# Renumbering of source groups and destination blocks: edge loads, sort key, node tables and output store

A Trainium2 kernel in Tile, reviewed for correctness before it was run.

## The reference

~~~python
import numpy as np
def setup_inputs():
    num_nodes, in_features, out_features = 4096, 64, 64
    num_edges = 50000
    n_heads = 4
    return {
        "x": np.random.randn(num_nodes, in_features).astype(np.float32),
        "edge_index": np.random.randint(0, num_nodes, (2, num_edges)).astype(np.int32),
        "weight": np.random.randn(n_heads, in_features, out_features).astype(np.float32) * 0.02,
        "att_src": np.random.randn(n_heads, out_features).astype(np.float32) * 0.02,
        "att_dst": np.random.randn(n_heads, out_features).astype(np.float32) * 0.02,
    }
def reference(x: np.ndarray, edge_index: np.ndarray, weight: np.ndarray,
              att_src: np.ndarray, att_dst: np.ndarray) -> np.ndarray:
    num_nodes, in_features = x.shape
    n_heads, _, out_features = weight.shape
    x_proj = np.zeros((n_heads, num_nodes, out_features), dtype=np.float32)
    for h in range(n_heads):
        x_proj[h] = x @ weight[h]
    src_nodes = edge_index[0]
    dst_nodes = edge_index[1]
    num_edges = len(src_nodes)
    edge_scores = np.zeros((n_heads, num_edges), dtype=np.float32)
    for h in range(n_heads):
        src_att = np.sum(x_proj[h, src_nodes] * att_src[h], axis=-1)
        dst_att = np.sum(x_proj[h, dst_nodes] * att_dst[h], axis=-1)
        edge_scores[h] = src_att + dst_att
    edge_scores = np.where(edge_scores > 0, edge_scores, 0.2 * edge_scores)
    output = np.zeros((n_heads, num_nodes, out_features), dtype=np.float32)
    for h in range(n_heads):
        for i in range(num_edges):
            dst = dst_nodes[i]
            src = src_nodes[i]
            output[h, dst] += np.exp(edge_scores[h, i]) * x_proj[h, src]
    for h in range(n_heads):
        for dst in range(num_nodes):
            edges_to_dst = np.where(dst_nodes == dst)[0]
            if len(edges_to_dst) > 0:
                total = np.sum(np.exp(edge_scores[h, edges_to_dst]))
                output[h, dst] /= (total + 1e-8)
    return output.transpose(1, 0, 2).reshape(num_nodes, -1).astype(np.float32)
import numpy as _np_drawn
_drawn = setup_inputs
def setup_inputs():
    _np_drawn.random.seed(189195722)
    return _drawn()
~~~

## The kernel before

This version passed the check below.

Parts that the change does not touch are left out, as marked.

~~~python
import dataclasses
from contextlib import ExitStack
import numpy as np
import concourse.bass as bass
import concourse.tile as tile
from concourse import mybir
from concourse._compat import with_exitstack
from concourse.masks import make_identity
P = 128
ALPHA = 0.2
F32 = mybir.dt.float32
BF16 = mybir.dt.bfloat16
I32 = mybir.dt.int32
OP = mybir.AluOpType
ACTF = mybir.ActivationFunctionType
AX = mybir.AxisListType.X
PSUM = bass.MemoryType.PSUM
L = 512
RUN = 8
NR = P // RUN
RL = RUN * L
RUN1 = 4
SETS = RUN // RUN1 * 2
W1 = L // SETS
W2 = 128
BD = 128
FINE = 2
SOON = 13
WARM = 26
EARLY = 12
REST = 2
LATER = 34
KPAD = float(1 << 24)
LOW = 80
HIGH = 24
BLOCK = 1 << 15
HALF = 1 << 14
FIELD = ~0x7F80
def av(a, off, *dims):
    return dataclasses.replace(a, offset=a.offset + off, ap=[list(a.ap[0])] + [list(d) for d in dims])
@with_exitstack
def kernel_body(ctx: ExitStack, tc: tile.TileContext, x: bass.AP, edge_index: bass.AP,
                         weight: bass.AP, att_src: bass.AP, att_dst: bass.AP, out: bass.AP):
    nc = tc.nc
    V, S, G, T = nc.vector, nc.scalar, nc.gpsimd, nc.tensor
    N, Din = x.shape
    H, _, Dout = weight.shape
    E = edge_index.shape[1]
    NB = N // P
    ND = -(-N // BD)
    NI = -(-ND // 8)
    SG = N // NR
    C = H * Dout
    CW = C + H
    XC = Din + H
    assert (N, Din, H, Dout) == (4096, 64, 4, 64)
    E0, rem = divmod(E, P)
    EL = E0 + (rem > 0)
    assert EL <= L
    t64 = edge_index.tensor
    ei = dataclasses.replace(t64, shape=[t64.shape[0], t64.shape[1], 2], dtype=I32).ap()
    skey1 = nc.dram_tensor("gat_sorted1", (1, P * L + W1), F32).ap()
    skey2 = nc.dram_tensor("gat_sorted2", (1, P * L + W2), I32).ap()
    bin_dram = nc.dram_tensor("gat_bins", (8 * NI, NR, 2, W2), BF16).ap()
    cst = ctx.enter_context(tc.tile_pool(name="cst", bufs=1))
    order = ExitStack()
    order.enter_context(tc.manual_schedule())
    eS = cst.tile([P, EL, 2], I32)
    eD = cst.tile([P, EL, 2], I32)
    EH = EL // 2
    for e in (slice(0, EH), slice(EH, E0)):
        for t, k, eng in ((eS, 0, nc.sync), (eD, 1, nc.scalar)):
            eng.dma_start(out=t[:, e, :], in_=ei[k, 0:P * E0, :].rearrange("(p e) c -> p e c", p=P)[:, e, :])
    if rem:
        r0 = rem // 32 * 32
        V.memset(eS[r0:P, E0, :], N)
        V.memset(eD[r0:P, E0, :], 0)
        for t, k, eng in ((eS, 0, nc.sync), (eD, 1, nc.scalar)):
            eng.dma_start(out=t[0:rem, E0, :], in_=ei[k, P * E0:E, :])
    pidx = cst.tile([P, 1], I32)
    G.iota(pidx[:], pattern=[[1, 1]], base=0, channel_multiplier=1)
    io = cst.tile([P, P], I32)
    G.iota(io[:], pattern=[[1, P]], base=0, channel_multiplier=0)
    ident = cst.tile([P, P], F32)
    make_identity(nc, ident[:])
    def bits(name, shift, mask):
        i = cst.tile([P, 1], I32, name=f"{name}_i")
        f = cst.tile([P, 1], F32, name=f"{name}_f")
        V.tensor_scalar(out=i[:], in0=pidx[:], scalar1=shift, scalar2=mask, op0=OP.logical_shift_right,
                        op1=OP.bitwise_and)
        G.tensor_copy(out=f[:], in_=i[:])
        return f
    sj = []
    for j in range(3):
        f = bits(f"b{j}", j, 1)
        G.tensor_scalar(out=f[:], in0=f[:], scalar1=-2.0, scalar2=1.0, op0=OP.mult, op1=OP.add)
        sj.append(f)
    sig4 = cst.tile([P, 1], F32)
    G.tensor_tensor(out=sig4[:], in0=sj[0][:], in1=sj[1][:], op=OP.mult)
    sig8 = cst.tile([P, 1], F32)
    G.tensor_tensor(out=sig8[:], in0=sig4[:], in1=sj[2][:], op=OP.mult)
    ioF = cst.tile([P, P], F32)
    V.tensor_copy(out=ioF[:], in_=io[:])
    nb1 = cst.tile([P, NR + 1], F32)
    V.tensor_scalar(out=nb1[:], in0=ioF[:, 0:NR + 1], scalar1=-float(SG), scalar2=0.5, op0=OP.mult, op1=OP.add)
    p8 = bits("p8", 3, 15)
    p4 = bits("p4", 2, 31)
    p16 = bits("p16", 4, 7)
    pm16 = bits("pm16", 0, 15)
    pm8 = bits("pm8", 0, 7)
    assert BD * SG == BLOCK and N * SG == BLOCK * ND
    upper = -float(BLOCK * ND - 1) / 2
    mid = cst.tile([P, 2], F32)
    V.memset(mid[:, 0:1], 0.5 - N // 2)
    V.memset(mid[:, 1:2], upper)
    eps = cst.tile([P, 1], F32)
    G.memset(eps[:], 1e-8)
    ones = cst.tile([P, 1], F32)
    G.memset(ones[:], 1.0)
    goff = cst.tile([P, 1], F32)
    G.tensor_scalar(out=goff[:], in0=p8[:], scalar1=-float(SG * N), scalar2=None, op0=OP.mult)
    nb2 = cst.tile([P, ND + 1], F32)
    G.tensor_scalar(out=nb2[:], in0=ioF[:, 0:ND + 1], scalar1=-float(BD * SG), scalar2=-float(N * SG), op0=OP.mult,
                    op1=OP.max)
    G.tensor_scalar(out=nb2[:], in0=nb2[:], scalar1=0.5, scalar2=None, op0=OP.add)
    pF = cst.tile([P, 2], F32)
    G.tensor_copy(out=pF[:, 0:1], in_=pidx[:])
    G.tensor_scalar(out=pF[:, 1:2], in0=pF[:, 0:1], scalar1=float(P), scalar2=None, op0=OP.add)
    off1 = cst.tile([P, SETS], F32)
    for i in range(SETS):
        G.tensor_scalar(out=off1[:, i:i + 1], in0=pm8[:], scalar1=float(RUN1 * L), scalar2=float(8 * i * RUN1 * L),
                        op0=OP.mult, op1=OP.add)
    off2 = cst.tile([P, 1], F32)
    G.tensor_scalar(out=off2[:], in0=pm16[:], scalar1=float(RL), scalar2=None, op0=OP.mult)
    boff = cst.tile([P, NI], F32)
    pg = cst.tile([P, 1], F32)
    G.tensor_scalar(out=pg[:], in0=pm16[:], scalar1=-float(N * SG), scalar2=None, op0=OP.mult)
    for i in range(NI):
        G.tensor_scalar(out=boff[:, i:i + 1], in0=p16[:], scalar1=-float(BLOCK), scalar2=-float(8 * i * BLOCK),
                        op0=OP.mult, op1=OP.add)
        G.tensor_tensor(out=boff[:, i:i + 1], in0=boff[:, i:i + 1], in1=pg[:], op=OP.add)
    m16 = cst.tile([P, 16], F32)
    G.tensor_scalar(out=m16[:], in0=ioF[:, 0:16], scalar1=p8[:, 0:1], scalar2=None, op0=OP.is_equal)
    m8 = cst.tile([P, 8], F32)
    G.tensor_scalar(out=m8[:], in0=ioF[:, 0:8], scalar1=p16[:, 0:1], scalar2=None, op0=OP.is_equal)
    sel1 = cst.tile([P, SETS, P], F32)
# ... lines 147 to 149 left out
    sel2 = cst.tile([P, P], F32)
    G.tensor_scalar(out=sel2[:], in0=av(ioF[:], 0, [0, 8], [1, 16]), scalar1=p8[:, 0:1], scalar2=None,
                    op0=OP.is_equal)
    pad = cst.tile([1, W1], F32)
    G.memset(pad[:], KPAD)
    nc.gpsimd.dma_start(out=skey1[0:1, P * L:P * L + W1], in_=pad[:])
    padi = cst.tile([1, W2], I32)
    G.tensor_copy(out=padi[:], in_=pad[:, 0:W2])
    nc.gpsimd.dma_start(out=skey2[0:1, P * L:P * L + W2], in_=padi[:])
    identb = cst.tile([P, P], BF16)
    xa = cst.tile([P, NB, XC], BF16)
    AB = P + H
    adb = cst.tile([P, ND, AB], BF16)
    Wbd = cst.tile([P, 2, P], F32)
    wi1 = cst.tile([P, SETS], I32)
    ws1 = cst.tile([P, SETS], F32)
    we1 = cst.tile([P, SETS], F32)
    ws2 = cst.tile([P, NI], F32)
    we2 = cst.tile([P, NI], F32)
    over = cst.tile([1, 1], I32)
    long = cst.tile([P, 1], F32)
    most = cst.tile([1, 2], I32)
    class Sorter:
        def __init__(self, pool):
            self.a = [None, *(pool.tile([P, L], F32, name=n) for n in ("sA", "sB", "sZ", "sY"))]
        def begin(self, first):
            self.a[0] = first
            self.cur = 0
        def step(self, ring=4):
            s = self.a[self.cur]
            self.cur = self.cur % ring + 1
            return s, self.a[self.cur]
        def half(self, j, to=None):
            s, d = self.step()
            d = to or d
            h = 1 << j
            for o, op in ((0, OP.min), (h, OP.max)):
                V.tensor_tensor(out=av(d[:], o, [2 * h, L // (2 * h)], [1, h]),
                                in0=av(s[:], 0, [2 * h, L // (2 * h)], [1, h]),
                                in1=av(s[:], h, [2 * h, L // (2 * h)], [1, h]), op=op)
        def apart(self, j, width=L, cut=L // 2, right=False, at=0, mirror=False, opposed=False, ring=4, to=None):
            s, d = self.step(ring)
            d = to or d
            h = 1 << j
            n = width // (2 * h)
            whole = (0, [2 * h, n], [1, h])
            m = cut // (2 * h)
            if n > 1:
                parts = [(0, [2 * h, m], [1, h]), (2 * h * m, [2 * h, n - m], [1, h])]
            else:
                parts = [(0, [1, h // 2]), (h // 2, [1, h // 2])]
            if right and n > 1:
                parts.reverse()
            for (o, *dims), op in ((parts[0], OP.min), (whole, OP.max), (parts[1], OP.min)):
                low = at + o
                top = op == OP.max
                if mirror:
                    turned = [*dims[:-1], [-1, dims[-1][1]]]
                    i0 = o % (2 * h)
                    out = av(d[:], low + h * top, *dims)
                    in0 = av(s[:], low + h * top, *dims)
                    in1 = av(s[:], low - i0 + 2 * h - 1 - i0 - h * top, *turned)
                else:
                    out, in0, in1 = av(d[:], low + h * top, *dims), av(s[:], low, *dims), av(s[:], low + h, *dims)
                if opposed:
                    V.scalar_tensor_tensor(out=out, in0=in1, scalar=-1.0, in1=in0, op0=OP.mult, op1=op)
                else:
                    V.tensor_tensor(out=out, in0=in0, in1=in1, op=op)
        def pairs(self, alone):
            k = 8
            was = self.cur
            for at in (0, L // 2):
                self.cur = was
                self.apart(k - 1, L // 2, at=at, mirror=True)
                for j in range(k - 2, k - 1 - alone, -1):
                    self.apart(j, L // 2, L // 4, True, at)
            for j in range(k - 1 - alone, -1, -1):
                self.apart(j)
        def rows(self, first, n=L):
            w8 = -(-n // 8) * 8
            w128 = n // 128 * 128 if n % 128 <= 8 else L
            for k in range(first, 10):
                w = w8 if k <= 3 else w128 if k <= 7 else L
                if k <= 7:
                    for j in range(k - 1, -1, -1):
                        self.apart(j, w, 256 if k == 7 else 192, mirror=j == k - 1, ring=3)
                        if k == 4 and j == 2 and w < w8:
                            V.tensor_copy(out=self.a[1][:, w:w8], in_=self.a[3][:, w:w8])
                else:
                    self.apart(k - 1, w, mirror=True)
                    for j in range(k - 2, -1, -1):
                        self.apart(j, w if j > 6 else w128 if j > 2 else w8, right=k == 9)
                if k == 7:
                    assert self.cur == 1
        def turn(self, parts):
            s, d = self.step()
            w = L // parts
            for i in reversed(range(parts)):
                V.transpose(out=d[:, i * w:(i + 1) * w], in_=s[:, i * w:(i + 1) * w])
        def runs(self, size, then, to=None, fine=0, between=()):
            sig, levels = (sig4, 2) if size == 4 else (sig8, 3)
            s, z = self.step()
            y = self.step()[1]
            halves = (slice(L // 2, L), slice(0, L // 2))
            for c in halves:
                S.activation(out=y[:, c], in_=s[:, c], func=ACTF.Identity, scale=sig[:, 0:1])
            then()
            for c in reversed(halves):
                V.stream_shuffle(out=z[:, c], in_=s[:, c], mask=[p ^ 1 for p in range(32)])
            d = self.step()[1]
            for c in halves:
                V.scalar_tensor_tensor(out=d[:, c], in0=av(z[:], L - 1 - c.start, [-1, L // 2]), scalar=sig[:, 0:1],
                                       in1=y[:, c], op0=OP.mult, op1=OP.min)
            s, d = self.step()
            V.tensor_scalar(out=d[:], in0=s[:], scalar1=sj[0][:, 0:1], scalar2=None, op0=OP.mult)
            for m in range(1, levels):
                for j in range(8, -1, -1):
# ... lines 267 to 283 left out
    def below(pool, v, n, nbnd, nt, room):
        sgn = pool.tile([P, room + 1], F32, name="sgn")
        G.memset(sgn[:, 0:1], float(n))
        junk = pool.tile([P, n], F32, name="junk")
# ... lines 288 to 292 left out
    def counts(pp, sgn, nt, sels):
        ps = pp.tile([P, len(sels), nt + 1], F32, name="cnt_ps")
# ... lines 295 to 297 left out
    def bounds(pool, ps):
        cnt = pool.tile([P, SETS, NR + 1], F32, name="cnt")
        pick = [pool.tile([P, SETS, NR], F32, name=f"pick{o}") for o in range(2)]
        sum = [pool.tile([P, SETS], F32, name=f"sum{o}") for o in range(2)]
# ... lines 302 to 312 left out
    class Stretches:
        def __init__(self, pool):
            self.cnt = pool.tile([P, 8 * NI + 1], F32, name="cnt")
            self.pick = [pool.tile([P, NI, 8], F32, name=f"pick{o}") for o in range(2)]
            self.sum = [pool.tile([P, NI], F32, name=f"sum{o}") for o in range(2)]
            self.at = [pool.tile([P, NI], I32, name=f"at{o}") for o in range(2)]
            self.to = [pool.tile([P, NI], I32, name=f"to{o}") for o in range(2)]
# ... lines 320 to 334 left out
    def longest(pool, pp, k):
        ws, we = ((ws1, we1), (ws2, we2))[k]
        ps = pp.tile([1, P], F32, name=f"mx_ps{k}")
        mx = pool.tile([P, ws.shape[1]], F32, name=f"mx{k}")
        V.tensor_tensor(out=mx[:], in0=we[:], in1=ws[:], op=OP.subtract)
        mx1 = pool.tile([P, 1], F32, name=f"mxr{k}")
# ... lines 341 to 343 left out
    def excess(pool, win):
        side = 1 << FINE
        d = pool.tile([P, SETS + NI + 2 * NI * side], F32, name="over_d")
        mx = pool.tile([P, 1], F32, name="over_m")
# ... lines 348 to 360 left out
    def fetch(pool, skey, start, n, to, what):
# ... lines 362 to 364 left out
        else:
            wi = pool.tile([P, w], I32, name=f"wi{what}")[:]
# ... lines 367 to 370 left out
    def group(pool, pp, start, between=(), busy=None, scores=None):
        fetch(pool, skey1, start, W1, raw, 1)
        kr = pool.tile([P, L], F32, name="kr")
        for c in (slice(0, L // 2), slice(L // 2, L)):
            S.activation(out=kr[:, c], in_=raw[:, c], func=ACTF.Identity, bias=goff[:, 0:1])
        sgn, todo = below(pool, kr[:], L, nb2, ND, 8 * NI)
        for f in todo[:SOON]:
            f()
        so.begin(raw)
        so.pairs(5)
        so.rows(9)
        st = Stretches(pool)
        def then():
            if between:
                for to, n in ((xa[:, :, 0:H], 0), (adb[:, :, P:AB], NB)):
                    S.copy(out=to, in_=scores[:, n:n + NB, :])
            for f in todo[SOON:]:
                f()
            if between:
                busy(EARLY, (sel2[:], sgn[:, WARM:WARM + 1]))
            st.ps = counts(pp, sgn, 8 * NI, [sel2[:]])
            if between:
                S.copy(out=adb[:, :, 0:P], in_=av(identb[:], 0, [0, ND], [1, P]))
                busy(LATER)
        ki = pool.tile([P, L], I32, name="ki")
        quiet = lambda keys: None
        store(skey2, so.runs(RUN, then, ki, FINE, [lambda keys: st.count(), *(between or (quiet, quiet)),
                                        *(lambda keys, f=f: f() for f in st.steps(0))]))
        return st
    def tables(pr, pps, scores):
        S.copy(out=identb[:], in_=ident[:])
        xf = pr.tile([P, NB, Din], F32)
        nc.scalar.dma_start(out=xf[:], in_=x.rearrange("(b p) d -> p b d", p=P))
        wS = pr.tile([Din, H, Dout], F32)
        nc.scalar.dma_start(out=wS[:], in_=weight.rearrange("h c o -> c h o"))
        attbd = pr.tile([P, 2, 4], F32)
        G.memset(attbd[:], 0.0)
        for h in range(H):
            for k, a in enumerate((att_src, att_dst)):
                nc.gpsimd.dma_start(out=attbd[(h % 2) * 64:(h % 2) * 64 + 64, h // 2, 2 * k + h % 2:2 * k + h % 2 + 1],
                                    in_=a[h:h + 1, :].rearrange("a o -> o a"))
# ... lines 412 to 415 left out
        uv = pr.tile([Din, 2, H], F32)
        for i in range(2):
            ps = pps.tile([P, Din], F32, tag="pp")
            T.transpose(out=ps[:], in_=wS[:, 2 * i:2 * i + 2, :], identity=ident[0:Din, 0:Din])
            wT = pr.tile([P, Din], F32, name=f"wT{i}")
            S.copy(out=wT[:], in_=ps[:])
            ps2 = pps.tile([Din, 4], F32, tag="pp")
            T.matmul(out=ps2[:], lhsT=wT[:], rhs=attbd[:, i, :], start=True, stop=True)
            S.copy(out=uv[:, :, 2 * i:2 * i + 2], in_=av(ps2[:], 0, [2, 2], [1, 2]))
        S.copy(out=xa[:, :, H:XC], in_=xf[:])
        xT = pr.tile([Din, N], F32)
        place = lambda n: 2 * n % N + 2 * n // N
        for q in range(NB // 4):
            ps = pps.tile([Din, 4, P], F32, tag="pp")
            for i in range(4):
                T.transpose(out=ps[:, i, :], in_=xf[:, 4 * q + i, :], identity=ident[:])
            S.copy(out=av(xT[:], place(4 * q * P), [2, 4 * P]), in_=av(ps[:], 0, [1, 4 * P]))
            if q == 3:
                yield
        assert NB == ND
        for k, nodes in enumerate((lambda b: av(xT[:], place(b * P), [2, P]), lambda b: xT[:, b * BD:(b + 1) * BD])):
            for b in range(NB):
                T.matmul(out=scores[:, k * NB + b, :], lhsT=nodes(b), rhs=uv[:, k, :], start=(k == 0 and b == 0), stop=True,
                         skip_group_check=True)
    NT = NR
    VW = Dout + 2
    AW = H * VW
    class Windows:
        def __init__(self, pool, start):
            self.win = pool.tile([P, NI, W2], I32, name="win")
            self.r = pool.tile([P, NI, W2], I32, name="r")
            self.t = pool.tile([P, NI, 2, W2], I32, name="t")
            self.tb = pool.tile([P, NI, 2, W2], BF16, name="tb")
            fetch(pool, skey2, start, W2, self.win[:].rearrange("p i e -> p (i e)"), 2)
        def unpack(self, i):
            t, tb = self.t[:, i], self.tb[:, i]
            r = self.r[:, i, :]
            V.tensor_scalar(out=r, in0=self.win[:, i, :], scalar1=boff[:, i:i + 1], scalar2=None, op0=OP.add)
            V.tensor_scalar(out=t[:, 1, :], in0=r, scalar1=7, scalar2=None, op0=OP.logical_shift_right)
            V.tensor_scalar(out=t[:, 0, :], in0=r, scalar1=FIELD, scalar2=None, op0=OP.bitwise_and)
            (G if i else V).tensor_copy(out=tb, in_=t)
            nc.sync.dma_start(out=bin_dram[8 * i:8 * i + 8].rearrange("b g k e -> (b g) k e"), in_=tb)
    CH = ((0, 6), (6, 6), (12, 4))
    AHEAD = 5
    S0 = P + H
    XW = 208
    PW = 256
    class Blocks:
        def __init__(self, ctx, sink):
            pool = lambda **kw: ctx.enter_context(tc.tile_pool(**kw))
# ... lines 466 to 473 left out
            self.narrow = sink.apart and [self.wp.tile([P, 3 * NT * W2], BF16, name=f"oh{i}") for i in range(2)]
# ... lines 475 to 478 left out
        def load(self, b, parts=((0, NT),)):
            if b < ND:
                t = self.bcp.tile([P, 2 * NT * W2], BF16, name="bc")
# ... lines 482 to 486 left out
        def spread(self, b, c, tb, row, copy):
            if c == 0:
                self.bc[b] = self.bcp.tile([P, 2 * NT * W2], BF16, name="bc")
            t0, n = CH[c]
            ps = self.psx.tile([P, CH[0][1], PW], F32, name="ps")
            for i in range(n):
                T.matmul(out=ps[:, i, :], lhsT=av(identb[:], row(t0 + i), [0, P]), rhs=tb, start=(i % 2 == 0),
                         stop=True, skip_group_check=True)
            copy(out=self.bc[b][:, t0 * PW:(t0 + n) * PW], in_=av(ps[:], 0, [1, n * PW]))
        def onehot(self, b, t0=0, nt=NT, between=lambda: None):
            if b >= ND:
                between()
                return
            narrow = self.narrow and b > 0
            if t0 == 0:
                self.oh[b] = self.narrow[b % 2] if narrow else (self.wp if self.narrow else self.bp).tile(
                    [P, 3 * NT * W2], BF16, name="oh")
            oh, bc = self.oh[b], self.bc[b]
            lo, hi = (LOW, HIGH) if narrow else (W2, 0)
            e = (2 * t0 * W2, [2 * W2, nt], [1, W2 + lo])
            V.tensor_scalar(out=av(oh[:], *e), in0=av(bc[:], *e), scalar1=pF[:, 0:1], scalar2=None, op0=OP.is_equal)
            between()
            V.tensor_scalar(out=av(oh[:], (2 * NT + t0) * W2 + hi, [W2, nt], [1, W2 - hi]),
                            in0=av(bc[:], (2 * t0 + 1) * W2 + hi, [2 * W2, nt], [1, W2 - hi]),
                            scalar1=pF[:, 1:2], scalar2=None, op0=OP.is_equal)
        def gather(self, b, c, told=False):
            if b >= ND:
                return
            oh = self.oh[b]
            if c == 0:
                self.ex[b] = self.bp.tile([P, 2, H, NT, 2], BF16, name="ex")
                self.xs[b] = self.bp.tile([P, NT, XW], BF16, name="xs")
            ex, xs = self.ex[b], self.xs[b]
            t0, n = CH[c]
            ps = self.psx.tile([P, CH[0][1], PW], F32, name="ps")
            hot = lambda k: oh[:, k * W2:(k + 1) * W2]
            kinds = [lambda i, t, **how: T.matmul(out=ps[:, i, P:P + XC], lhsT=hot(2 * t + 1), rhs=xa[:, 2 * t, :], **how),
                     lambda i, t, **how: T.matmul(out=ps[:, i, 0:S0], lhsT=hot(2 * t), rhs=adb[:, b, :], **how),
                     lambda i, t, **how: T.matmul(out=ps[:, i, P:P + XC], lhsT=hot(2 * NT + t), rhs=xa[:, 2 * t + 1, :],
                                                  **how)]
            if c == 0 and b > 2:
                kinds = [kinds[0], kinds[2], kinds[1]]
            for i in range(n):
                for k in range(2):
                    kinds[k](i, t0 + i, start=(i % 2 == 0 and k == 0), stop=False, skip_group_check=True)
            for i in range(n):
                kinds[2](i, t0 + i, start=False, stop=True, skip_group_check=True)
            if told:
                assert n % 2 == 0 and n < CH[0][1]
                T.matmul(out=ps[0:1, n, 0:1], lhsT=long[:], rhs=ones[:], start=True, stop=True)
                V.tensor_scalar(out=over[:], in0=ps[0:1, n, 0:1], scalar1=0.5, scalar2=None, op0=OP.is_gt)
            for k, scale in enumerate((1.0, ALPHA)):
                S.activation(out=av(ex[:], 2 * (k * H * NT + t0), [2, n], [2 * NT, H], [1, 2]),
                             in_=av(ps[:], P, [PW, n], [1, H], [0, 2]), func=ACTF.Exp, scale=scale)
            S.copy(out=xs[:, t0:t0 + n, 0:P + XC], in_=ps[:, 0:n, 0:P + XC])
            if c == len(CH) - 1:
                self.oh.pop(b), self.bc.pop(b)
        def weights(self, b, t0=0, n=NT):
            if b >= ND:
                return
            ex = self.ex[b]
            if t0 == 0:
                self.val[b] = self.bp.tile([P, NT, AW], BF16, name="val")
            V.tensor_tensor(out=av(self.val[b][:], t0 * AW + Dout, [VW, H], [AW, n], [1, 2]),
                            in0=ex[:, 0, :, t0:t0 + n], in1=ex[:, 1, :, t0:t0 + n], op=OP.max)
            if t0 + n == NT:
                self.ex.pop(b)
        def values(self, b, t0=0, n=NT):
            xs, val = self.xs[b][:], self.val[b][:]
            self.full.add(b)
# ... lines 557 to 562 left out
        def lastly(self, b, c):
            t0, n = CH[c]
            xs, ex = self.xs[b], self.ex[b]
            if c == 0:
                self.wv[b] = []
                self.val[b] = self.bp.tile([P, NT, AW], BF16, name="val")[:].rearrange("p t c -> p (t c)")
            wv = self.wp.tile([P, H, n, 2], BF16, name=f"wv{c}")
# ... lines 570 to 576 left out
        def last(self, b):
            xs, val = self.xs[b], self.val[b]
            self.sink.project(b - 2)
            acc = self.psa.tile([P, L], F32, name="acc")[:, 0:H]
            ps = [self.psx.tile([P, CH[0][1], PW], F32, name="ps") for i in range(2)]
# ... lines 582 to 603 left out
            self.sink.finish(b, [t[:, 2, 0:P] for t in ps], self.psa.tile([P, L], F32, name="wait", tag="acc")[:])
        def sums(self, b, t0=0, n=NT, between={}):
            xs, val = self.xs[b], self.val[b]
            if t0 == 0:
                self.acc = self.psa.tile([P, L], F32, name="acc")
# ... lines 609 to 618 left out
        def start(self):
# ... lines 620 to 622 left out
            self.weights(0)
        def run(self, first=0, also={}, checks=()):
            checks = list(checks)
            told = first + len(checks) + 1 if checks else -1
# ... lines 627 to 662 left out
    class Finish:
        def __init__(self, ctx):
            self.apart = True
            self.den, self.sum, self.aT, self.inv = {}, {}, {}, {}
            self.fp = ctx.enter_context(tc.tile_pool(name="fin", bufs=2))
            self.psf = ctx.enter_context(tc.tile_pool(name="ps_f", bufs=1, space=PSUM))
            self.pt = None
        def take(self, b, acc):
            self.sum[b] = self.fp.tile([P, C], F32, name="sum")
            S.copy(out=self.sum[b][:], in_=av(acc, 0, [VW, H], [1, Dout]))
            self.den[b] = self.fp.tile([P, H], F32, name="den")
            S.activation(out=self.den[b][:], in_=av(acc, Dout, [VW, H]), func=ACTF.Identity, bias=eps[:, 0:1])
        def turn(self, b):
            if b not in self.sum:
                return
            if self.pt is None:
                self.pt = self.psf.tile([P, 2 * C], F32, name="pt", tag="pf")
# ... lines 680 to 683 left out
        def keep(self, b):
            if b not in self.sum:
                return
            assert self.turned == b
            self.sum.pop(b)
            self.aT[b] = self.fp.tile([P, C], F32, name="aT")
            S.copy(out=self.aT[b][:], in_=self.pt[:, C:2 * C])
        def project(self, b):
            for k in range(2):
# ... lines 693 to 695 left out
        def invert(self, b):
            if b not in self.den:
                return
            self.inv[b] = self.fp.tile([P, H], F32, name="inv")
            V.reciprocal(out=self.inv[b][:], in_=self.den.pop(b)[:])
        def scaled(self, b, res, pf, h, n):
            V.tensor_tensor(out=res[:, h:h + n], in0=av(pf, 0, [Dout, n], [1, Dout]),
                            in1=av(self.inv[b][:], h, [1, n], [0, Dout]), op=OP.mult)
        def store(self, b, res):
            nc.sync.dma_start(out=out.rearrange("(c b a) e -> b a c e", c=2, b=ND)[b],
                              in_=res[:].rearrange("p h o -> p (h o)"))
        def give(self, b):
            if b not in self.aT:
                return
            self.aT.pop(b)
            res = self.fp.tile([P, H, Dout], F32, name="res", bufs=3)
            self.scaled(b, res, self.pt[:, 0:C], 0, H)
            self.store(b, res)
        def take_turned(self, b, acc, at):
            n = acc.shape[-1]
            if n == H:
                self.den[b] = self.fp.tile([P, H], F32, name="den")
                S.activation(out=self.den[b][:], in_=acc, func=ACTF.Identity, bias=eps[:, 0:1])
                return
            part = self.fp.tile([P, n], F32, name=f"part{at}")
            S.copy(out=part[:], in_=acc)
            self.aT.setdefault(b, []).append(part[:])
        def finish(self, b, to, wait):
            self.invert(b)
            res = self.fp.tile([P, H, Dout], F32, name="res", bufs=3)
            for k, t in enumerate(self.aT.pop(b)):
                T.matmul(out=to[k], lhsT=t, rhs=Wbd[:, k, :], start=True, stop=True, skip_group_check=True)
                self.scaled(b, res, to[k], k * H // 2, H // 2)
            self.store(b, res)
            hold, held = res[:].rearrange("p h o -> p (h o)")[:, P:C], self.fp.tile([P, 1], F32, name="held")
            T.matmul(out=wait[:, 0:1], lhsT=hold, rhs=hold[:, 0:1], start=True, stop=True)
# ... lines 732 to 735 left out
            V.tensor_copy(out=self.fp.tile([1, 1], F32, name="held")[:], in_=wait[0:1, 1:2])
# ... lines 737 to 752 left out
    def advance(pool, ws, we, w, what):
        n = ws.shape[1]
        at = pool.tile([P, n], F32, name=f"at{what}")
        gone = pool.tile([P, n], F32, name=f"gone{what}")
        V.tensor_tensor(out=gone[:], in0=ws[:], in1=we[:], op=OP.is_ge)
        V.tensor_scalar(out=at[:], in0=ws[:], scalar1=-1.0, scalar2=float(P * L), op0=OP.mult, op1=OP.add)
        V.tensor_tensor(out=at[:], in0=at[:], in1=gone[:], op=OP.mult)
        V.tensor_tensor(out=at[:], in0=at[:], in1=ws[:], op=OP.add)
        V.tensor_scalar(out=ws[:], in0=ws[:], scalar1=float(w), scalar2=None, op0=OP.add)
        return at
    key = cst.tile([P, L], F32)
    raw = cst.tile([P, L], F32)
    so = Sorter(cst)
    first = ExitStack()
    so1 = first.enter_context(tc.tile_pool(name="sort1", bufs=1))
    pr = first.enter_context(tc.tile_pool(name="pre", bufs=1))
    blocks = Blocks(first, Finish(first))
    class Lent:
        def __init__(self, pool, tag):
            self.pool, self.tag = pool, tag
        def tile(self, shape, dt, name="lent", tag=None):
            return self.pool.tile(shape, dt, name=name, tag=self.tag)
    few = Lent(blocks.sink.psf, "pf")
    scores = blocks.psa.tile([P, NB + ND, H], F32, name="scores", tag="acc")
    sli = so1.tile([P, EL], I32)
    dli = so1.tile([P, EL], I32)
    uF = so1.tile([P, EL], F32)
    dF = so1.tile([P, EL], F32)
    kF = so1.tile([P, EL], F32)
    so.begin(key)
    for t in (key, so.a[1]):
        V.memset(t[:, EL:L], KPAD)
    sgn, todo = below(so1, av(eS[:], 0, [2, EL]), EL, nb1, NR, NR)
    for i, (e, n) in enumerate(((0, EH), (EH, EL - EH))):
        c = slice(e, e + n)
        S.activation(out=dF[:, c], in_=av(eD[:], 2 * e, [2, n]), func=ACTF.Sign, bias=mid[:, 0:1], scale=1.0)
        S.activation(out=dF[:, c], in_=dF[:, c], func=ACTF.Identity, bias=mid[:, 1:2], scale=upper)
        if i:
            for f in todo:
                f()
    def keyed(e, n):
        src = av(eS[:], 2 * e, [2, n])
        dst = av(eD[:], 2 * e, [2, n])
        c = slice(e, e + n)
        add = dict(op0=OP.mult, op1=OP.add)
        return [lambda: V.tensor_scalar(out=sli[:, c], in0=src, scalar1=2 * N - SG, scalar2=None, op0=OP.bitwise_and),
                lambda: V.tensor_scalar(out=dli[:, c], in0=dst, scalar1=BD // 2 - 1, scalar2=None, op0=OP.bitwise_and),
                lambda: V.scalar_tensor_tensor(out=uF[:, c], in0=sli[:, c], scalar=float(N // BD - 1), in1=src, **add),
                lambda: V.scalar_tensor_tensor(out=kF[:, c], in0=dli[:, c], scalar=1.0 / SG - 1.0, in1=dst, **add),
                lambda: V.scalar_tensor_tensor(out=uF[:, c], in0=kF[:, c], scalar=2.0 * SG / BD, in1=uF[:, c], **add),
                lambda: V.scalar_tensor_tensor(out=key[:, c], in0=uF[:, c], scalar=float(BD), in1=dF[:, c], **add)]
    left, right = keyed(0, EH), keyed(EH, EL - EH)
    for f in (*left[:4], right[0], left[4], right[1], left[5], *right[2:]):
        f()
    cps = counts(few, sgn, NR, [sel1[:, i, :] for i in range(SETS)])
    rest = tables(pr, Lent(blocks.psx, "ps"), scores)
    next(rest)
    blocks.clear()
    so.rows(1, EL)
    store(skey1, so.runs(RUN1, lambda: next(rest, None)))
    bounds(so1, cps)
    with first as st:
        so2 = st.enter_context(tc.tile_pool(name="sort2", bufs=1))
        def busy(n, behind=None):
            t = blocks.psa.tile([P, L], F32, name="warm", tag="acc")
# ... lines 818 to 821 left out
        kb0 = so2.tile([P, W2], I32)
        t0 = so2.tile([P, 2, W2], I32)
        tb0 = so2.tile([P, 2, W2], BF16)
        def relative(keys):
            V.tensor_scalar(out=kb0[:], in0=keys[:, 0:W2], scalar1=goff[:, 0:1], scalar2=None, op0=OP.add)
        def split(keys):
            V.tensor_scalar(out=t0[:, 0, :], in0=kb0[:], scalar1=FIELD, scalar2=None, op0=OP.bitwise_and)
            V.tensor_scalar(out=t0[:, 1, :], in0=kb0[:], scalar1=7, scalar2=None, op0=OP.logical_shift_right)
            S.copy(out=tb0[:], in_=t0[:])
            for c in range(len(CH)):
                blocks.spread(0, c, tb0[:], lambda t: RUN * t, S.copy)
                if c:
                    busy(4 - c)
        stretches = group(so2, few, wi1[:], (relative, split), busy, scores)
        win = Windows(cst, stretches.to[0][:])
        for c in range(len(CH)):
            blocks.onehot(0, *CH[c])
# ... lines 839 to 869 left out
    with tc.If(again[0] > 0, label="done"):
        with tc.tile_pool(name="all", bufs=1) as al:
            with tc.tile_pool(name="pp2", bufs=1, space=PSUM) as pp2:
                longest(al, pp2, 0)
            n1 = room(0, EL)
            total = al.tile([P, ND, AW], F32)
            V.memset(total[:], 0.0)
            with tc.For_i(0, n1, W1):
                at1 = advance(al, ws1, we1, W1, 1)
                with tc.tile_pool(name="sort3", bufs=1) as so3, tc.tile_pool(name="pp3", bufs=1, space=PSUM) as pp3:
# ... lines 880 to 883 left out
                with tc.For_i(0, m2, W2):
                    with ExitStack() as st:
                        win = Windows(st.enter_context(tc.tile_pool(name="win", bufs=1)), advance(al, ws2, we2, W2, 2)[:])
# ... lines 887 to 903 left out
_INS = ['x', 'edge_index', 'weight', 'att_src', 'att_dst']
_OUTS = [((4096, 256), 'float32')]
def kernel(**inputs):
# ... lines 907 to 913 left out
    for name in _INS:
# ... lines 915 to 918 left out
        args.append(nc.dram_tensor(f"in_{name}_dram", a.shape, _mybir.dt.from_np(a.dtype), kind="ExternalInput").ap())
    for i, (shape, dtype) in enumerate(_OUTS):
        dt = _mybir.dt.from_np(_np.dtype(dtype))
        args.append(nc.dram_tensor(f"out_{i}_dram", shape, dt, kind="ExternalOutput").ap())
# ... lines 923 to 928 left out
~~~

## The change

The change regroups source nodes by their low four bits and makes each destination block 128 consecutive nodes. Edges, `x` and the output then move in long contiguous runs. The sort key keeps its fields (group, block, source within group, destination within block) but needs fewer instructions and no ScalarE sign step. The right half of the last key instruction is moved into the first sorting step, behind an instruction that reads only the left half.

~~~diff
--- before.py
+++ after.py
@@ -66,12 +66,12 @@
     order = ExitStack()
     order.enter_context(tc.manual_schedule())
     eS = cst.tile([P, EL, 2], I32)
     eD = cst.tile([P, EL, 2], I32)
-    EH = EL // 2
-    for e in (slice(0, EH), slice(EH, E0)):
+    EH = -(-EL // 2)
+    for e0, e1 in ((0, EH), (EH, E0)):
         for t, k, eng in ((eS, 0, nc.sync), (eD, 1, nc.scalar)):
-            eng.dma_start(out=t[:, e, :], in_=ei[k, 0:P * E0, :].rearrange("(p e) c -> p e c", p=P)[:, e, :])
+            eng.dma_start(out=t[:, e0:e1, :], in_=ei[k, P * e0:P * e1, :].rearrange("(p e) c -> p e c", p=P))
     if rem:
         r0 = rem // 32 * 32
         V.memset(eS[r0:P, E0, :], N)
         V.memset(eD[r0:P, E0, :], 0)
@@ -101,19 +101,15 @@
     G.tensor_tensor(out=sig8[:], in0=sig4[:], in1=sj[2][:], op=OP.mult)
     ioF = cst.tile([P, P], F32)
     V.tensor_copy(out=ioF[:], in_=io[:])
     nb1 = cst.tile([P, NR + 1], F32)
-    V.tensor_scalar(out=nb1[:], in0=ioF[:, 0:NR + 1], scalar1=-float(SG), scalar2=0.5, op0=OP.mult, op1=OP.add)
+    V.tensor_scalar(out=nb1[:], in0=ioF[:, 0:NR + 1], scalar1=-1.0, scalar2=0.5, op0=OP.mult, op1=OP.add)
     p8 = bits("p8", 3, 15)
     p4 = bits("p4", 2, 31)
     p16 = bits("p16", 4, 7)
     pm16 = bits("pm16", 0, 15)
     pm8 = bits("pm8", 0, 7)
     assert BD * SG == BLOCK and N * SG == BLOCK * ND
-    upper = -float(BLOCK * ND - 1) / 2
-    mid = cst.tile([P, 2], F32)
-    V.memset(mid[:, 0:1], 0.5 - N // 2)
-    V.memset(mid[:, 1:2], upper)
     eps = cst.tile([P, 1], F32)
     G.memset(eps[:], 1e-8)
     ones = cst.tile([P, 1], F32)
     G.memset(ones[:], 1.0)
@@ -186,9 +182,9 @@
             for o, op in ((0, OP.min), (h, OP.max)):
                 V.tensor_tensor(out=av(d[:], o, [2 * h, L // (2 * h)], [1, h]),
                                 in0=av(s[:], 0, [2 * h, L // (2 * h)], [1, h]),
                                 in1=av(s[:], h, [2 * h, L // (2 * h)], [1, h]), op=op)
-        def apart(self, j, width=L, cut=L // 2, right=False, at=0, mirror=False, opposed=False, ring=4, to=None):
+        def apart(self, j, width=L, cut=L // 2, right=False, at=0, mirror=False, opposed=False, ring=4, to=None, then=None):
             s, d = self.step(ring)
             d = to or d
             h = 1 << j
             n = width // (2 * h)
@@ -214,8 +210,11 @@
                 if opposed:
                     V.scalar_tensor_tensor(out=out, in0=in1, scalar=-1.0, in1=in0, op0=OP.mult, op1=op)
                 else:
                     V.tensor_tensor(out=out, in0=in0, in1=in1, op=op)
+                if then:
+                    then()
+                    then = None
         def pairs(self, alone):
             k = 8
             was = self.cur
             for at in (0, L // 2):
@@ -224,16 +223,17 @@
                 for j in range(k - 2, k - 1 - alone, -1):
                     self.apart(j, L // 2, L // 4, True, at)
             for j in range(k - 1 - alone, -1, -1):
                 self.apart(j)
-        def rows(self, first, n=L):
+        def rows(self, first, n=L, then=None):
             w8 = -(-n // 8) * 8
             w128 = n // 128 * 128 if n % 128 <= 8 else L
             for k in range(first, 10):
                 w = w8 if k <= 3 else w128 if k <= 7 else L
                 if k <= 7:
                     for j in range(k - 1, -1, -1):
-                        self.apart(j, w, 256 if k == 7 else 192, mirror=j == k - 1, ring=3)
+                        self.apart(j, w, 256 if k == 7 else 192, mirror=j == k - 1, ring=3, then=then)
+                        then = None
                         if k == 4 and j == 2 and w < w8:
                             V.tensor_copy(out=self.a[1][:, w:w8], in_=self.a[3][:, w:w8])
                 else:
                     self.apart(k - 1, w, mirror=True)
@@ -399,9 +399,10 @@
         return st
     def tables(pr, pps, scores):
         S.copy(out=identb[:], in_=ident[:])
         xf = pr.tile([P, NB, Din], F32)
-        nc.scalar.dma_start(out=xf[:], in_=x.rearrange("(b p) d -> p b d", p=P))
+        nc.scalar.dma_start(out=xf[:].rearrange("p (u g) d -> p u (g d)", u=2),
+                            in_=x.rearrange("(u p g) d -> p u (g d)", u=2, g=NR))
         wS = pr.tile([Din, H, Dout], F32)
         nc.scalar.dma_start(out=wS[:], in_=weight.rearrange("h c o -> c h o"))
         attbd = pr.tile([P, 2, 4], F32)
         G.memset(attbd[:], 0.0)
@@ -423,18 +424,18 @@
             T.matmul(out=ps2[:], lhsT=wT[:], rhs=attbd[:, i, :], start=True, stop=True)
             S.copy(out=uv[:, :, 2 * i:2 * i + 2], in_=av(ps2[:], 0, [2, 2], [1, 2]))
         S.copy(out=xa[:, :, H:XC], in_=xf[:])
         xT = pr.tile([Din, N], F32)
-        place = lambda n: 2 * n % N + 2 * n // N
+        place = lambda j: j // NR * NR * P + j % NR
         for q in range(NB // 4):
             ps = pps.tile([Din, 4, P], F32, tag="pp")
             for i in range(4):
                 T.transpose(out=ps[:, i, :], in_=xf[:, 4 * q + i, :], identity=ident[:])
-            S.copy(out=av(xT[:], place(4 * q * P), [2, 4 * P]), in_=av(ps[:], 0, [1, 4 * P]))
+            S.copy(out=av(xT[:], place(4 * q), [1, 4], [NR, P]), in_=ps[:])
             if q == 3:
                 yield
         assert NB == ND
-        for k, nodes in enumerate((lambda b: av(xT[:], place(b * P), [2, P]), lambda b: xT[:, b * BD:(b + 1) * BD])):
+        for k, nodes in enumerate((lambda b: av(xT[:], place(b), [NR, P]), lambda b: xT[:, b * BD:(b + 1) * BD])):
             for b in range(NB):
                 T.matmul(out=scores[:, k * NB + b, :], lhsT=nodes(b), rhs=uv[:, k, :], start=(k == 0 and b == 0), stop=True,
                          skip_group_check=True)
     NT = NR
@@ -519,11 +520,11 @@
             ex, xs = self.ex[b], self.xs[b]
             t0, n = CH[c]
             ps = self.psx.tile([P, CH[0][1], PW], F32, name="ps")
             hot = lambda k: oh[:, k * W2:(k + 1) * W2]
-            kinds = [lambda i, t, **how: T.matmul(out=ps[:, i, P:P + XC], lhsT=hot(2 * t + 1), rhs=xa[:, 2 * t, :], **how),
+            kinds = [lambda i, t, **how: T.matmul(out=ps[:, i, P:P + XC], lhsT=hot(2 * t + 1), rhs=xa[:, t, :], **how),
                      lambda i, t, **how: T.matmul(out=ps[:, i, 0:S0], lhsT=hot(2 * t), rhs=adb[:, b, :], **how),
-                     lambda i, t, **how: T.matmul(out=ps[:, i, P:P + XC], lhsT=hot(2 * NT + t), rhs=xa[:, 2 * t + 1, :],
+                     lambda i, t, **how: T.matmul(out=ps[:, i, P:P + XC], lhsT=hot(2 * NT + t), rhs=xa[:, NR + t, :],
                                                   **how)]
             if c == 0 and b > 2:
                 kinds = [kinds[0], kinds[2], kinds[1]]
             for i in range(n):
@@ -701,10 +702,9 @@
         def scaled(self, b, res, pf, h, n):
             V.tensor_tensor(out=res[:, h:h + n], in0=av(pf, 0, [Dout, n], [1, Dout]),
                             in1=av(self.inv[b][:], h, [1, n], [0, Dout]), op=OP.mult)
         def store(self, b, res):
-            nc.sync.dma_start(out=out.rearrange("(c b a) e -> b a c e", c=2, b=ND)[b],
-                              in_=res[:].rearrange("p h o -> p (h o)"))
+            nc.sync.dma_start(out=out[b * BD:(b + 1) * BD, :], in_=res[:].rearrange("p h o -> p (h o)"))
         def give(self, b):
             if b not in self.aT:
                 return
             self.aT.pop(b)
@@ -776,40 +776,36 @@
     scores = blocks.psa.tile([P, NB + ND, H], F32, name="scores", tag="acc")
     sli = so1.tile([P, EL], I32)
     dli = so1.tile([P, EL], I32)
     uF = so1.tile([P, EL], F32)
-    dF = so1.tile([P, EL], F32)
     kF = so1.tile([P, EL], F32)
     so.begin(key)
     for t in (key, so.a[1]):
         V.memset(t[:, EL:L], KPAD)
-    sgn, todo = below(so1, av(eS[:], 0, [2, EL]), EL, nb1, NR, NR)
-    for i, (e, n) in enumerate(((0, EH), (EH, EL - EH))):
-        c = slice(e, e + n)
-        S.activation(out=dF[:, c], in_=av(eD[:], 2 * e, [2, n]), func=ACTF.Sign, bias=mid[:, 0:1], scale=1.0)
-        S.activation(out=dF[:, c], in_=dF[:, c], func=ACTF.Identity, bias=mid[:, 1:2], scale=upper)
-        if i:
-            for f in todo:
-                f()
+    sgn, todo = below(so1, sli[:], EL, nb1, NR, NR)
     def keyed(e, n):
         src = av(eS[:], 2 * e, [2, n])
         dst = av(eD[:], 2 * e, [2, n])
         c = slice(e, e + n)
         add = dict(op0=OP.mult, op1=OP.add)
-        return [lambda: V.tensor_scalar(out=sli[:, c], in0=src, scalar1=2 * N - SG, scalar2=None, op0=OP.bitwise_and),
-                lambda: V.tensor_scalar(out=dli[:, c], in0=dst, scalar1=BD // 2 - 1, scalar2=None, op0=OP.bitwise_and),
-                lambda: V.scalar_tensor_tensor(out=uF[:, c], in0=sli[:, c], scalar=float(N // BD - 1), in1=src, **add),
-                lambda: V.scalar_tensor_tensor(out=kF[:, c], in0=dli[:, c], scalar=1.0 / SG - 1.0, in1=dst, **add),
-                lambda: V.scalar_tensor_tensor(out=uF[:, c], in0=kF[:, c], scalar=2.0 * SG / BD, in1=uF[:, c], **add),
-                lambda: V.scalar_tensor_tensor(out=key[:, c], in0=uF[:, c], scalar=float(BD), in1=dF[:, c], **add)]
+        return [lambda: V.tensor_scalar(out=sli[:, c], in0=src, scalar1=N + NR - 1, scalar2=None, op0=OP.bitwise_and),
+                lambda: V.tensor_scalar(out=dli[:, c], in0=dst, scalar1=N - BD, scalar2=None, op0=OP.bitwise_and),
+                lambda: V.scalar_tensor_tensor(out=kF[:, c], in0=dli[:, c], scalar=float(BLOCK // BD - 1), in1=dst, **add),
+                lambda: V.scalar_tensor_tensor(out=uF[:, c], in0=sli[:, c], scalar=float(N * SG * NR // BD - 1), in1=src,
+                                               **add),
+                lambda: V.scalar_tensor_tensor(out=key[:, c], in0=uF[:, c], scalar=float(BD // NR), in1=kF[:, c], **add)]
     left, right = keyed(0, EH), keyed(EH, EL - EH)
-    for f in (*left[:4], right[0], left[4], right[1], left[5], *right[2:]):
+    for f in (*left, *right[:2]):
+        f()
+    if rem:
+        V.tensor_scalar(out=sli[:, E0:EL], in0=sli[:, E0:EL], scalar1=float(NR), scalar2=None, op0=OP.min)
+    for f in (*right[2:4], *todo):
         f()
     cps = counts(few, sgn, NR, [sel1[:, i, :] for i in range(SETS)])
     rest = tables(pr, Lent(blocks.psx, "ps"), scores)
     next(rest)
     blocks.clear()
-    so.rows(1, EL)
+    so.rows(1, EL, right[4])
     store(skey1, so.runs(RUN1, lambda: next(rest, None)))
     bounds(so1, cps)
     with first as st:
         so2 = st.enter_context(tc.tile_pool(name="sort2", bufs=1))
~~~

## The check

The check is the build for the chip, then a run in the instruction-level simulator with its race detector on. The run must end, and the outputs must be finite and agree with the reference within bounds. The ways it can end:

A. it passes
B. a data race: two accesses to the same memory (SBUF, PSUM or DRAM) that nothing orders, a PSUM bank conflict among them
C. a semaphore race: a wait that different increments can meet, or an increment or clear that is not ordered with a wait and can change what the wait sees
D. deadlock or hang: instructions wait on each other for ever, whether the build finds the cycle, the simulator stops, or the run times out
E. NaN or inf turns up in an output or on the way
F. wrong values: finite, but they differ from the reference by more than the check allows
G. a read of memory that was never written or still holds another tile's data, or an access out of bounds
H. the build refuses the kernel: no space, an operand or instruction that the hardware rules do not allow, or a check of the builder such as low-precision accumulation
I. the chip stops the program with an error

## The review, before the run

**Key arithmetic (most at stake).** Here N=4096, SG=256, NR=16, BD=128, EL=391, E0=390, rem=80.
- `sli` is `src & 4111`, which is src%16 for a real edge.
- `kF` is dli·255+dst = block·32768 + (dst&127).
- `uF` is sli·131071+src = sli·131072 + 16·(src>>4).
- Eight times `uF` plus `kF` gives group·2^20 + block·2^15 + (src>>4)·2^7 + (dst&127).

The largest real key is 2^24−1, so every step is exact in fp32. The fields match the old key, so `goff`, `nb2`, `boff`, `FIELD` and the shift by 7 still fit.

**Pad edges.** A pad has src=4096, so `sli` is first 4096, and the `OP.min` on column E0 makes it 16. That write comes after `right[:2]` and before `right[2:4]` and `todo`. The pad key becomes 8·(16·131071+4096) = 16809856. This is no longer equal to `KPAD` (16777216), but it is a multiple of 128 and exact.

In rows 80–127 the sorter's shortened widths (384 and 392) can leave 16809856 at column 391, ahead of `KPAD` at 392. Min and max commute with a monotone map that merges the two pad values, so real keys still land where they did. Only the order among pads differs. In the tightest window (group 15, block 31) a pad has r=65408. Then `t0`=32768 and the shifted field is 511, so neither one-hot matches.

**Counts.** `nb1` is now −t+0.5 and is applied to `sli`. For t=16 every real edge gives −1 and a pad gives +1, so pads stay outside group 15. The sign passes run after all of `sli` is written and clamped.

**Deferred key write.** `rows(1, EL, right[4])` reaches `apart` with h=1, width 392, cut 192. Its first min reads key columns 0–191. `left` wrote 0–195. `then()` writes 196–390 before the whole-width max reads 0–391. Column 391 is covered by the `KPAD` memset. All of these are VectorE operations in program order with tracked dependencies. `then` is cleared in both `apart` and `rows`, so it fires once.

**Edge loads.** The slices cover 128·196 and 128·194 edges, and the tail starts at 49920. Every edge is loaded once. The memset and tail DMA on column 390 are unchanged.

**Node tables.** `xf[p, 16u+g]` holds node 2048u+16p+g. The gather uses `xa[:, t, :]` for src>>4 below 128 and `xa[:, NR + t, :]` above, which agrees. `place(j)` is 2048·(j//16)+j%16. The copy `[1, 4], [NR, P]` puts transposed node 16p+g at its natural column, with largest index 4095. Four consecutive j never cross u. Scores for k=0 read `place(b)` with step 16, matching `xa`. Scores for k=1 read 128 consecutive nodes, matching `adb` and dst&127.

**Output.** Block b, partition p is node 128b+p, and `out[b * BD:(b + 1) * BD, :]` says the same.

**PSUM, slots, build.** The scores accumulation flags, the PSUM tiles and their tags are unchanged. `dF` and `mid` are gone and no visible line uses them. The rearranges merge contiguous dims only. The int32 in-place min is an ordinary tensor_scalar.

**Least trusted place.** That is the overflow path under `again`, partly left out. Windows hold 128 edges against a mean of about 98, so a regrouping can change whether this path runs for this seed. It would fail if it wrote `out` with its own node order. The store is factored into `Finish.store`, which did change, and the remaining inputs (`xa`, `adb`, keys) agree with one another. The narrow limits `LOW` and `HIGH` see the same distribution as before and are guarded by `excess`.

Chances: A 87%, B 2%, C 1%, D 2%, E 1%, F 4%, G 1%, H 2%, I 0%.

Forecast: A.

## The result

The version passed the check. It also gave the right result on a Trainium2 chip.

## Which parts matter

Each of these was run through the same check:

- the change without its part at lines 70 to 105 (from `EH = EL // 2`) of the kernel before: gave wrong values ("output 0 (4096, 256): relative error 2.192e+00 (under 2e-2 is asked for); farthest at (2395, 181): 0.7642021775245667 for 0.026863843202590942")

## Why

The change renumbers nodes in several places at once, so it holds only if all of them use one numbering. In the lines shown they do.

**Key.** With N=4096, SG=256, NR=16 and BD=128, `scalar1=N + NR - 1` gives src%16 for a real edge. `uF` is then sli·131072 + 16·(src>>4), and `kF` is block·2^15 + (dst&127). The last step, with `float(BD // NR)` = 8, makes group·2^20 + block·2^15 + (src>>4)·2^7 + (dst&127). The largest real key is 2^24−1, exact in fp32. The fields sit where `FIELD`, the shift by 7, `goff` and `boff` expect them, so the unchanged unpacking still works.

**Count boundaries.** The sign passes now read `sli[:]` instead of the raw source, so `nb1` must step by 1, not by SG. The run without the part at lines 70 to 105 decides this: it gave wrong values, relative error 2.192e+00. That part holds both the new edge loads and the new `nb1`. The old loads only assign edges to other partitions and columns, the same way for `eS` and `eD`, and the result sums over edges, so by reading they do not explain an error of this size. With the old factor −256, t=1 tests sli−255.5, which is negative for every edge, so every edge counts into group 0. The removed `mid` has no remaining reader among the lines shown.

**Pads.** A pad has src=4096, so `sli` starts at 4096. The line with `scalar1=float(NR)` and `op0=OP.min` makes it 16 before `uF` and the sign passes read it. The pad key is 16809856, above every real key and a multiple of 128, so exact. Without the clamp the key would be 8·(4096·131071+4096) = 2^32, too large for the int32 tile `ki` (not run). The pad key now differs from `KPAD`, which is 2^24. Merging the two values is a monotone map, and min and max commute with it, so only pads can be out of order among themselves. In the last window a pad unpacks to 32768 and 511, which match no one-hot row.

**Late key write.** `so.rows(1, EL, right[4])` lets the first min run before the right part of `key` exists. That min has cut 192 and reads columns 0–191, while `left` wrote 0–195. `right[4]` fills 196–390 before the whole-width max, and the `KPAD` memset covers 391. A cut beyond EH, or `then` called after the max, would have read unwritten columns (not run). The run with the part left out had EH=195, which still covers 192, and it reported wrong values, not an unwritten read.

**Tables and output.** `xf` slot 16u+g on partition p holds node 2048u+16p+g. The gather uses `xa[:, t, :]` and `xa[:, NR + t, :]` for the two halves of src>>4. `place(j)` with `[1, 4], [NR, P]` restores natural order in `xT`, and both score loops read it by the matching order. `out[b * BD:(b + 1) * BD, :]` agrees with dst&127 as the row within a block. Keeping the old `2 * t` index in the gather would have paired most edges with other nodes' rows (not run).

**Not settled.** Only one part was left out in a run, so the other places rest on reading. Nothing shown says whether the path under `again` ran for this seed, and part of it is left out.

## On a chip

The version did give the right result on a Trainium2 chip. A hazard to know on a chip is a same-engine read straight after a write, as in `right[4]` followed by the max that reads `key`: the Trainium skill's page "VectorE: DVE Perf Modes" says the chip can read stale data in such a case without a wait. Supplying that wait is the builder's task; the printed code does not show it.

## The review in hindsight

The forecast was right. The step that decided it was writing the key out as "group·2^20 + block·2^15 + (src>>4)·2^7 + (dst&127)" and then checking every table, gather index and store against those fields.

Its paragraph on counts, "`nb1` is now −t+0.5 and is applied to `sli`", named the one coupling that the run with a part left out confirms. The deferred write was closed with actual column ranges, 0–191 read against 0–195 written. The changed pad value was followed through the sort and the unpacking instead of being assumed equal to `KPAD`.

One small gap: it noted the clamp to 16 but did not say what it protects. The unclamped key would be 2^32, outside the int32 keys. The overflow path was left with a stated doubt, which is fair given the lines left out.

## What to carry to other kernels

When a kernel's numbering changes, write the packed key as a sum of bit fields and check each producer and consumer against it: loads, count boundaries, tables, gather indices and the output store. A boundary constant must change together with the quantity it is compared with; here the run without the new load and boundary part gave finite wrong values. Keep packed keys exact as well: the Trainium skill's page "VectorE: DVE Perf Modes" gives the engine's integer exactness only below 2^24, so pad values at or above it need their own check.
